# A change to a kernel

A Trainium2 kernel in raw Bass. Each change is traced through the code before it is run; then its result is given, and at the end why.

## The inputs

From the reference program:

~~~python
D_MODEL = 1024
BATCH = 1
SEQ = 512
DEPTH = 1
D_MIX = D_MODEL
D_LRU = D_MIX // 2
LRU_HEADS = 8
LRU_HEAD_DIM = D_LRU // LRU_HEADS
CONV_WIDTH = 4
LRU_C = 8.0
D_GLA = D_MIX - D_LRU
GLA_HEADS = 4
GLA_DV = D_GLA // GLA_HEADS
GLA_DK = GLA_DV // 2
GLA_GATE_RANK = 16
GLA_GATE_NORM = 16.0
GLA_CHUNK = 64
N_GROUPS = 4
EXPERTS_PER_GROUP = 8
N_EXPERTS = N_GROUPS * EXPERTS_PER_GROUP
TOP_K = 2
D_EXPERT = D_MODEL // 2
MOE_BLOCK = 256
D_IN_PROJ = 2 * D_LRU + 2 * GLA_HEADS * GLA_DK + 2 * D_GLA + GLA_GATE_RANK
EPS = 1e-6
NORM_EPS = 1e-6
PLE_DIM = 256
RW_HEADS = 8
RW_HEAD_DIM = 64
RW_WIDTH = RW_HEADS * RW_HEAD_DIM
RW_DECAY_LORA = 64
RW_ICLR_LORA = 64
RW_GATE_LORA = 128
RW_GN_EPS = 64e-5
RW_COLS = 3 * RW_WIDTH + 2 * RW_DECAY_LORA + 2 * RW_ICLR_LORA + RW_GATE_LORA
MLA_HEADS = 8
MLA_NOPE_DIM = 64
MLA_ROPE_DIM = 32
MLA_V_DIM = 64
MLA_QK_DIM = MLA_NOPE_DIM + MLA_ROPE_DIM
MLA_Q_RANK = 256
MLA_KV_RANK = 128
MLA_WIDTH = MLA_HEADS * MLA_V_DIM
Q_BLOCK = 128
def setup_inputs(seed=0):
    out = dict(first_inputs(seed))
    for name, value in second_inputs(seed + 1).items():
        if name != "x":
            out[name + "_2"] = value
    return out
def setup_inputs(seed=0):
    import zlib
    import numpy as np
    out = dict(_drawn_inputs(seed))
    spreads = {}
    factors = {'lru_br': 3.781,
     'gla_ba': 4.517,
     'b_coarse': 4.339,
     'b_fine': 3.286,
     'rw_w2_2': 23.03,
     'rw_a0_2': 3.059,
     'rw_gn_b_2': 22.791,
     'mla_g_qa_2': 7.237,
     'mla_g_kva_2': 2.732,
     'g_ple_2': 20.593,
     'rw_gn_w_2': 4.167}
    for name, (base, spread) in spreads.items():
        noise = np.random.default_rng([zlib.crc32(name.encode()), seed]).standard_normal(out[name].shape)
        drawn = base * np.exp(spread * noise) if base else spread * noise
        out[name] = __import__('jax').numpy.asarray(drawn.astype(out[name].dtype))
    for name, factor in factors.items():
        out[name] = (out[name] * factor).astype(out[name].dtype)
    return out
~~~

## The kernel

This version passes the check below. Parts that the changes do not touch are left out, as marked.

~~~python
import numpy as np
import concourse.bass as bass
from concourse import mybir
F32 = mybir.dt.float32
I32 = mybir.dt.int32
U32 = mybir.dt.uint32
ALU = mybir.AluOpType
ACT = mybir.ActivationFunctionType
AX = mybir.AxisListType.X
P = 128
T = 512
NT = 4
D = 1024
KD = 8
# ... lines 15 to 18 left out
NB = NE + NOV
NR = 9
RW = 2048
# ... lines 22 to 25 left out
class Engine:
    def __init__(self, sem, chain):
        self.sem, self.chain, self.items, self.last = sem, chain, [], None
# ... lines 29 to 35 left out
    def op(self, fn, *waits):
        self.wait(*waits)
        if self.chain:
            self.wait(self.last)
        t = Tok(self.sem)
        self.items.append((fn, t))
        self.last = t
        return t
    def dma(self, fn, lane, *waits):
        self.wait(*waits)
        t = lane.next()
        self.items.append((fn, t))
        return t
# ... lines 49 to 52 left out
    def begin(self, sem, flag):
# ... lines 54 to 59 left out
        self.main = (self.sem, self.last)
        self.sem = sem
        self.sems.append(sem)
    def end(self):
        self.items.append(("end", None))
        self.sem, self.last = self.main
# ... lines 66 to 71 left out
    def emit(self, e):
        own = {id(s) for s in self.sems}
        seen, before, cond = {}, {}, None
        regs, nreg = {}, 0
        def run(items, seen, form):
            for fn, t in items:
                if fn is None:
                    if seen.get(id(t.sem), 0) < t.val:
# ... lines 80 to 117 left out
class Lane:
    def __init__(self, sem):
        self.sem, self.n = sem, 0
    def next(self):
        self.n += 16
        t = Tok(self.sem, self.n)
        t.used = True
        return t
class Bank:
    def __init__(self, t):
        self.t, self.free = t, []
class Slot:
    def __init__(self, view, lane):
        self.view, self.lane, self.free, self.tok = view, lane, [], None
# ... lines 132 to 134 left out
def program(nc, I, out, stop=None):
    dbg = {}
    xbuf = nc.dram_tensor("xbuf", (T, D), F32, kind="Internal").ap()
    ybuf = nc.dram_tensor("ybuf", (NB * CAP, D), F32, kind="Internal").ap()
    top = [0]
# ... lines 140 to 142 left out
    banks = [Bank(t) for t in pst]
    PE = Engine(nc.alloc_semaphore("s_pe"), False)
    V = Engine(nc.alloc_semaphore("s_dve"), True)
    S = Engine(nc.alloc_semaphore("s_act"), True)
    G = Engine(nc.alloc_semaphore("s_pool"), True)
    SP = Engine(nc.alloc_semaphore("s_sp"), False)
    nlane = [0]
    lanes = []
    def lane(end=True):
        nlane[0] += 1
        ln = Lane(nc.alloc_semaphore(f"s_d{nlane[0]}"))
        if end:
            lanes.append(ln)
        return ln
    def alloc(*dims, parts=P):
        n = int(np.prod(dims))
        a = top[0]
        top[0] += n
        assert top[0] <= free_words, (top[0], free_words)
        return view(a, *dims, parts=parts)
# ... lines 163 to 172 left out
    def tt(E, o, a, b, op, *w):
        return E.op(lambda e: e.tensor_tensor(o, a, b, op), *w)
# ... lines 175 to 178 left out
    def stt(o, a, s, b, op0, op1, *w):
        return V.op(lambda e: e.scalar_tensor_tensor(out=o, in0=a, scalar=s, in1=b, op0=op0, op1=op1), *w)
# ... lines 181 to 184 left out
    def rcp(o, a, *w):
        return V.op(lambda e: e.reciprocal(o, a), *w)
    def act(o, a, f, *w, scale=1.0, bias=None, acc=None):
        kw = {}
        if bias is not None:
            kw["bias"] = bias
        if acc is not None:
            kw["accum_out"] = acc
        return S.op(lambda e: e.activation(o, a, f, scale=scale, **kw), *w)
    def mset(E, o, c, *w):
        return E.op(lambda e: e.memset(o, c), *w)
    def mm(o, l, r, start, stop_, *w):
        return PE.op(lambda e: e.matmul(o, l, r, start=start, stop=stop_), *w)
    def mma(o, l, r, start, stop_, *w):
        return PE.op(lambda e: e.matmul(o, l, r, start=start, stop=stop_, skip_group_check=True), *w)
    def tr(o, a, idn, *w):
        return PE.op(lambda e: e.transpose(o, a, idn), *w)
# ... lines 202 to 206 left out
    def barrier():
        last = [E.last for E in (PE, V, S, G)]
        for E in (PE, V, S, G):
            E.wait(*last)
        for b in banks:
            b.free = []
    def finish():
        SP.wait(*[Tok(ln.sem, ln.n) for ln in lanes if ln.n])
        for E in (PE, V, S, G, SP):
            E.number()
        with nc.Block() as block:
            @block.sync
            def _(e):
                SP.emit(e)
            @block.tensor
            def _(e):
                PE.emit(e)
            @block.vector
            def _(e):
                V.emit(e)
            @block.scalar
            def _(e):
                S.emit(e)
            @block.gpsimd
            def _(e):
                G.emit(e)
        return dbg
    slots = [Slot(alloc(RW), lane()) for _ in range(NR)]
    ring_pos = [0]
    def fetch(src, a, b):
        s = slots[ring_pos[0] % NR]
        assert ring_pos[0] < NR or s.free
        ring_pos[0] += 1
        v = s.view[:, 0:a * b].rearrange("p (a b) -> p a b", b=b)
        s.tok = SP.dma(lambda e: e.dma_start(v, src), s.lane, *s.free)
        s.free = []
        return s, v
    def cols(w, c0, n):
        return w[:, c0:c0 + n].rearrange("(j p) n -> p j n", p=P)
    ident = alloc(P)
# ... lines 247 to 259 left out
    epsc, onec, gnc = zcol[:, 0:1], zcol[:, 1:2], zcol[:, 2:3]
# ... lines 261 to 267 left out
    def columns(names, E):
        at, n = {}, 0
        for nm, c in names:
# ... lines 271 to 275 left out
        for nm, c in names:
            tok = E.dma(lambda e, nm=nm, c=c: e.dma_start(rt[at[nm]:at[nm] + c, :], rows(nm, c)), ln)
# ... lines 278 to 286 left out
    SP.wait(t_first)
# ... lines 288 to 290 left out
        x_t.append(S.dma(lambda e, t=t: e.dma_start(x[:, t, :], xr[:, t, :]), l_x[t], t_first))
    C2, turn_c2, _ = columns([("g_mix_2", 8), ("rw_mu_2", 15), ("rw_w0_2", 8), ("rw_a0_2", 8), ("rw_k_k_2", 4),
                        ("rw_k_a_2", 4), ("rw_r_k_2", 4), ("mla_g_qa_2", 2), ("mla_g_kva_2", 1),
                           ("g_ple_2", 8)], G)
    arena0 = None
    ss = alloc(NT)
    rs = alloc(NT)
    gt1 = alloc(D)
    gt2 = alloc(D)
# ... lines 300 to 306 left out
    def stats(junk, *w):
        for t in range(NT):
            act(junk, x[:, t, :], ACT.Square, *w, acc=ss[:, t:t + 1])
        a = act(rs[:, :], ss[:, :], ACT.Sqrt, scale=1.0 / D, bias=epsc)
        return rcp(rs[:, :], rs[:, :], a)
# ... lines 312 to 315 left out
    def turn(dst, src, tsrc, scale, bias, *w):
        for j in range(KD):
# ... lines 318 to 326 left out
            else:
                e = act(dst[:, j, :], b.t[:, :], ACT.Identity, tk, *w, scale=scale[:, j:j + 1],
                        bias=(bias[:, j:j + 1] if bias is not None else 0.0))
# ... lines 330 to 332 left out
    top[0] = arena0
    hT = alloc(KD, T)
# ... lines 335 to 356 left out
        b.free = [e]
# ... lines 358 to 366 left out
        b2.free = [e]
        return e
    def mod_rows(dst, which, b, b2):
        e = mod_row(which, b)
        for n in range(2):
# ... lines 372 to 375 left out
            e2 = tt(V, dst[:, n * 512:(n + 1) * 512], dst[:, n * 512:(n + 1) * 512], b2.t[:, :], ALU.add, tk, t_gt)
            b2.free = [e2]
        return e2
    def proj_T(b, w, c, t_w, *free, src=None, kd=KD, m=P, off=0):
        for k in range(kd):
            tk = mm(b.t[off:off + m, :], w[:, k, c:c + m], (hT if src is None else src)[:, k, :], k == 0, k == kd - 1,
                    *(list(t_w) + list(b.free) + list(free) if k == 0 else []))
        return tk
    top[0] = mark1
# ... lines 385 to 429 left out
    junk = hT.rearrange("p a b -> p (a b)")[:, 0:D]
    S.wait(*x_t)
    V.wait(*x_t)
    t_rs = stats(junk, t_const)
# ... lines 434 to 439 left out
        dbg.update(hT=hT)
# ... lines 441 to 446 left out
        tk = proj_T(banks[i], w, (i % 2) * P, [s.tok, *t_hT])
# ... lines 448 to 452 left out
    for i in range(4):
# ... lines 454 to 457 left out
        b.free = [t1]
# ... lines 459 to 465 left out
        b1, b2 = banks[4 + 2 * (i % 2)], banks[5 + 2 * (i % 2)]
        t1 = mm(b1.t[:, :], WR[:, i, :], xc[:, i, :], True, True, t_xc, t_wr, *b1.free)
        t2 = mm(b2.t[:, :], WI[:, i, :], xc[:, i, :], True, True, *b2.free)
        a1 = act(gr[:, i, :], b1.t[:, :], ACT.Sigmoid, t1, bias=C1["lru_br"][:, i:i + 1])
        a2 = act(gi[:, i, :], b2.t[:, :], ACT.Sigmoid, t2, bias=C1["lru_bi"][:, i:i + 1])
        b1.free, b2.free = [a1], [a2]
# ... lines 472 to 479 left out
        banks[i].free = [t_ge]
# ... lines 481 to 488 left out
        V.op(lambda e, i=i: e.tensor_tensor_scan(xc[:, i, :], gr[:, i, :], gi[:, i, :], 0.0, ALU.mult, ALU.add))
# ... lines 490 to 498 left out
        dbg.update(cat=cat, hT=hT)
        return finish()
    barrier()
    top[0] = mark1
# ... lines 503 to 511 left out
    top[0] = lg_end
    wr = view(arena0 + 8192, KD, 36)
# ... lines 514 to 517 left out
    t_wr2 = S.dma(lambda e: e.dma_start(brow[:, 4:36], I["b_fine"][0].partition_broadcast(P)), l_misc)
# ... lines 519 to 522 left out
    og = [alloc(4, P) for _ in range(2)]
# ... lines 524 to 531 left out
    tk = proj_T(b, wlr, 0, [t_wr], m=16)
    t1 = cp(V, lrT[0:16, :], b.t[0:16, :], tk)
    b.free = [t1]
    for i in range(2):
        b = banks[1 + i]
        tk = mm(b.t[:, :], wa2[0:16, i * P:(i + 1) * P], lrT[0:16, :], True, True, t1)
        t2 = ts(V, ls[:, i, :], b.t[:, :], C1["gla_ba"][:, i:i + 1], None, ALU.add, None, tk)
        b.free = [t2]
    stt(em[:, :, :], ls[:, :, :], -1.0, ls[:, :, :], ALU.mult, ALU.min)
    act(em[:, :, :], em[:, :, :], ACT.Exp, V.last)
    a1 = act(em[:, :, :], em[:, :, :], ACT.Ln, bias=onec)
    stt(ls[:, :, :], ls[:, :, :], 0.0, em[:, :, :], ALU.min, ALU.subtract, a1)
    for i in range(2):
        V.op(lambda e, i=i: e.tensor_tensor_scan(em[:, i, :], rmask, ls[:, i, :], 0.0, ALU.mult, ALU.add))
# ... lines 546 to 551 left out
    sq_, wq = fetch(cols(win, 1024, 256), KD, 256)
# ... lines 553 to 555 left out
        tk = proj_T(b, wq, i * P, [sq_.tok])
        e = stt(qd[:, i, :], b.t[:, :], 0.125, eb[:, i, :], ALU.mult, ALU.mult, tk, t_em)
        b.free = [e]
    sq_.free = [tk]
    for i in range(2):
        b = banks[5 + i]
        tk = proj_T(b, wk, i * P, [sk_.tok])
        tt(V, ki[:, i, :], b.t[:, :], em[:, i, :], ALU.mult, tk, t_ls)
        t_ke = tt(V, ke[:, i, :], b.t[:, :], ls[:, i, :], ALU.mult)
        b.free = [t_ke]
    sk_.free = [tk]
# ... lines 567 to 576 left out
        for s, _ in ws:
# ... lines 578 to 585 left out
        G.dma(lambda e, i=i, n=n: e.dma_start(
            ybuf[(NE + i) * CAP:(NE + i + n) * CAP, :].rearrange("(t p) d -> p t d", p=P), x[:, 0:n, :]), l_z, t_gg)
# ... lines 588 to 590 left out
    for t in range(NT):
        b = banks[3 + t % 2]
        for i in range(2):
            tk = tr(b.t[:, i * P:(i + 1) * P], ke[:, i, t * P:(t + 1) * P], ident, t_ke, *(b.free if i == 0 else []))
        t_kt = act(ket[:, t, :], b.t[:, 0:256], ACT.Copy, tk)
        b.free = [t_kt]
    t_st = mset(V, st[:, 0, :, :], 0.0)
    for c in range(7):
# ... lines 599 to 604 left out
        for i in range(2):
            t_st = stt(st[:, c + 1, i, :], st[:, c, i, :], eb[:, i, c * 64 + 63:c * 64 + 64],
                       b.t[:, i * P:(i + 1) * P], ALU.mult, ALU.add, tk)
        b.free = [t_st]
    tog = {}
    ggh = gg.rearrange("p t (i q e) -> p t q i e", q=2, e=P)
    for t in range(NT):
        sTt, ogt = sT[t % 2], og[t % 2]
# ... lines 613 to 622 left out
        for q in range(2):
# ... lines 624 to 633 left out
            a1 = act(ogt[:, 2 * q:2 * q + 2, :], b.t[:, 0:256].rearrange("p (h c) -> p h c", c=P), ACT.Copy, tk, *war)
# ... lines 635 to 637 left out
        a2 = act(hst[:, 1, :], hst[:, 0, :], ACT.Sqrt, V.last, scale=1.0 / P, bias=epsc)
        rcp(hst[:, 1, :], hst[:, 1, :], a2)
# ... lines 640 to 643 left out
        for h in range(4):
            tk = tr(b.t[:, h * P:(h + 1) * P], ogt[:, 2 * (h % 2) + h // 2, :], ident, t1, *(b.free if h == 0 else []))
        tog[t] = tk
        t_cat = act(cat[:, 4:8, t * P:(t + 1) * P], b.t[:, :].rearrange("p (h c) -> p h c", c=P), ACT.Copy, tk)
        b.free = [t_cat]
    t_catv = V.last
    V.wait(t_zf)
    h2T = view(arena0, KD, T)
    h2 = view(mark1 + 4096, NT, D)
    xnb = [st.rearrange("p c i e -> p (c i e)")[:, i * D:(i + 1) * D] for i in range(2)]
# ... lines 654 to 660 stand in the diff
            b = banks[n]
            for k in range(KD):
                tk = mm(b.t[:, 0:256], cat[:, k, t * P:(t + 1) * P], w[:, k, :], k == 0, k == KD - 1, s.tok, t_cat, t_catv,
                        *(b.free if k == 0 else []))
            s.free = [tk]
            e = tt(V, tmp[n % 2][:, 0:256], b.t[:, 0:256], gt1[:, n * 256:(n + 1) * 256], ALU.mult, tk)
            b.free = [e]
            e = tt(V, x[:, t, n * 256:(n + 1) * 256], x[:, t, n * 256:(n + 1) * 256], tmp[n % 2][:, 0:256], ALU.add)
        act(xnb[t % 2], x[:, t, :], ACT.Square, e, *f_xnb.get(t - 2, []), acc=ss[:, t:t + 1])
        a = act(rs[:, t:t + 1], ss[:, t:t + 1], ACT.Sqrt, scale=1.0 / D, bias=epsc)
        r = rcp(rs[:, t:t + 1], rs[:, t:t + 1], a)
        t_xnb[t] = act(xnb[t % 2], x[:, t, :], ACT.Copy, r, scale=rs[:, t:t + 1])
    def mix_turn(t):
        for n in range(2):
            b = banks[4 + n]
            for j in range(4):
                tk = tr(b.t[:, j * P:(j + 1) * P], xnb[t % 2][:, (4 * n + j) * P:(4 * n + j + 1) * P], ident, t_xnb[t],
                        *(b.free if j == 0 else []))
            o = h2T[:, 4 * n:4 * n + 4, t * P:(t + 1) * P]
            e = tt(V, o, b.t[:, :].rearrange("p (a b) -> p a b", b=P),
                   bc(modc[:, 3, 4 * n:4 * n + 4].unsqueeze(2), [P, 4, P]), ALU.mult, tk)
            b.free = [e]
# ... lines 683 to 690 stand in the diff
            a = act(h2[:, t, n * 512:(n + 1) * 512], b.t[:, :], ACT.Copy, tk)
            b.free = [a]
        t_h2.append(a)
    for t in range(NT + 2):
        if t < NT:
            mix_out(t)
# ... lines 697 to 700 left out
    l_sc = lane()
    t_hb = G.dma(lambda e: e.dma_start(xbuf.rearrange("(t p) d -> p t d", p=P), h2[:, :, :]), l_sc, *t_h2)
    if stop == "mix1":
        dbg.update(x=x, cat=cat)
        return finish()
    barrier()
    top[0] = arena0 + 8192 + (KD + 1) * 36
# ... lines 708 to 735 left out
    src = alloc(NB).bitcast(U32)
    moe_end = top[0]
# ... lines 738 to 741 left out
    ohs = alloc(8, P)
    ohb = alloc(8, NB)
    G.op(lambda e: e.iota(io4, [[1, 4]], base=0, channel_multiplier=0, allow_small_or_imprecise_dtypes=True))
    G.op(lambda e: e.iota(io32, [[1, NE]], base=0, channel_multiplier=0, allow_small_or_imprecise_dtypes=True))
# ... lines 746 to 756 stand in the diff
    co, fi = lgt[:, :, 0:4], lgt[:, :, 4:36].rearrange("p t (g e) -> p t e g", g=4)
    cmx, csm, gid, pg, dl, el = (sm[:, i, :] for i in range(6))
    cex = sm[:, 6:10, :].rearrange("p a b -> p (a b)").rearrange("p (t g) -> p t g", g=4)
    ctm = sm[:, 10:14, :].rearrange("p a b -> p (a b)").rearrange("p (t g) -> p t g", g=4)
# ... lines 761 to 764 left out
    a1 = act(ctm, cex, ACT.Exp, V.last)
    red(csm, ctm, ALU.add, a1)
    rcp(pg, csm)
    ts(V, ctm, cex, 0.0, -16.0, ALU.is_equal, ALU.mult)
    tt(V, ctm, ctm, bc(io4.unsqueeze(1), [P, NT, 4]), ALU.add, t_io)
# ... lines 770 to 776 left out
        V.op(lambda e, t=t: e.max(m8[:, t, :], f8[:, t, :]))
        V.op(lambda e, t=t: e.max_index(i8[:, t, :], m8[:, t, :], f8[:, t, :]))
    tt(V, dl, m8[:, :, 1], m8[:, :, 0], ALU.subtract)
    a1 = act(el, dl, ACT.Exp, V.last)
    ts(V, dl, el, 1.0, None, ALU.add, None, a1)
    rcp(dl, dl)
    tt(V, wts[:, 0, :], dl, pg, ALU.mult)
    tt(V, wts[:, 1, :], wts[:, 0, :], el, ALU.mult)
    for k, Mk in ((0, M1), (1, M2)):
        cp(V, rk[:, k, :], i8[:, :, k])
        stt(rk[:, k, :], gid, 8.0, rk[:, k, :], ALU.mult, ALU.add)
# ... lines 788 to 790 left out
    for t in range(NT + 1):
        for u in range(min(t + 1, NT)):
            tk = mm(b.t[:, t * NE:(t + 1) * NE], ltri if u == t else ones, M12[:, u, :], u == 0, u == min(t, NT - 1), t_M,
# ... lines 794 to 797 left out
    b.free = [e]
    ts(V, xe, c_, float(CAP), None, ALU.is_gt, None)
    for i in range(2, T // CAP):
        stt(xe, c_, float(i * CAP), xe, ALU.is_gt, ALU.add)
# ... lines 802 to 804 left out
    for k, Mk in ((0, M1), (1, M2)):
# ... lines 806 to 816 left out
        for i in range(2, T // CAP):
            stt(f_, r, float(i * CAP), f_, ALU.is_ge, ALU.add)
# ... lines 819 to 830 left out
    b.free = [t_src]
# ... lines 832 to 843 left out
        dbg.update(dsf=dsf, wts=wts)
        return finish()
    barrier()
    top[0] = arena0
# ... lines 848 to 853 left out
    top[0] = moe_end
# ... lines 855 to 913 left out
        s.tok = G.dma(lambda e: e.indirect_dma_start(
            s.view, None, m.rearrange("r (h c) -> (r h) c", c=RW),
            bass.IndirectOffsetOnAxis(ov2[n][:, blk - NE:blk - NE + 1], 0)), s.lane, t_any, *s.free)
        s.free = []
# ... lines 918 to 943 left out
        a1 = pair(S, blk, gated(512), gated(256), tg, *f_hs.get(blk - 2, []))
        B_g.free = [a1]
        e = pair(V, blk, upped(512), upped(256), a1, tk, *f_hh.get(blk - 2, []))
        B_u.free = [e]
# ... lines 948 to 962 left out
        B_h.free = [e]
# ... lines 964 to 1005 left out
    barrier()
    for E, nm in zip(four, ("pe", "dve", "act", "pool")):
        E.wait(t_any, t_zf)
        E.begin(nc.alloc_semaphore(f"s_ov_{nm}"), anyov[0:1, 0:1])
# ... lines 1010 to 1014 left out
    barrier()
    top[0] = arena0
    hT = alloc(KD, T)
    yml = alloc(4, T)
    keep = top[0]
    top[0] = moe_end
# ... lines 1021 to 1023 left out
    acc = [alloc(D) for _ in range(2)]
# ... lines 1025 to 1027 left out
    junk = alloc(D)
# ... lines 1029 to 1038 left out
        a1 = act(ac, ys[t % 2][0], ACT.Copy, ty[0], f_acc.get(t - 2), scale=wts[:, 0, t:t + 1])
# ... lines 1040 to 1045 left out
        a1 = act(rs2[:, n, t:t + 1], ss2[:, n, t:t + 1], ACT.Sqrt, scale=1.0 / D, bias=epsc)
# ... lines 1047 to 1052 left out
        a1 = act(xn[:, t, :], x[:, t, :], ACT.Copy, r, scale=rs2[:, 1, t:t + 1])
# ... lines 1054 to 1070 left out
        dbg.update(x=x)
        return finish()
    l_sx = lane()
    yx = ybuf[0:T, :].rearrange("(t p) d -> p t d", p=P)
    t_spill = SP.dma(lambda e: e.dma_start(yx, x[:, :, :]), l_sx, t_x2[NT - 1])
    if stop == "h2":
        dbg.update(hT=hT)
        return finish()
    barrier()
    top[0] = keep
    w2in = I["w_in_2"][0]
# ... lines 1082 to 1124 left out
        a1 = act(o, o, ACT.Sin, V.last)
# ... lines 1126 to 1142 left out
        a1 = act(cqs[:, i, :], cq[:, i, :], ACT.Square, e)
        b.free = [e]
# ... lines 1145 to 1147 left out
    b2 = banks[4]
    t2 = mm(b2.t[:, :], ones, cqs[:, 2, :], True, True)
    act(crs[:, 0, :], b.t[:, :], ACT.Sqrt, t1, scale=1.0 / 256, bias=epsc)
    a1 = act(crs[:, 1, :], b2.t[:, :], ACT.Sqrt, t2, scale=1.0 / 128, bias=epsc)
    b.free = b2.free = [a1]
# ... lines 1153 to 1156 left out
    sq_, wq = fetch(I["mla_w_qup_2"][0].rearrange("(j p) n -> p j n", p=P), 2, 768)
# ... lines 1158 to 1162 left out
    b, b2 = banks[5], banks[6]
# ... lines 1164 to 1166 left out
    b.free = b2.free = [e]
    for h in range(8):
        t_kr = cp(G, kT[R, h, :], krp[R, :], e)
    for h in range(8):
        b, b2 = banks[2 * (h % 3)], banks[2 * (h % 3) + 1]
# ... lines 1172 to 1175 left out
        a1 = act(qT[0:64, h, :], b.t[0:64, :], ACT.Copy, t1)
        t_q = rope(qT[R, h, :], b.t[R, :], b2.t[R, :], t1, t2, rt[h % 2][R, :])
        b.free, b2.free = [a1, t_q], [t_q]
        t_qa = a1
    sq_.free = [t2, t_wqr]
# ... lines 1181 to 1184 left out
        b.free = [t_k]
# ... lines 1186 to 1190 left out
        b.free = [t_vm]
    skv.free = [t1]
    barrier()
    SCALE = 96.0 ** -0.5
    top[0] = keep
# ... lines 1196 to 1203 left out
        tk = mm(b.t[:, :], qT[0:96, h, t * P:(t + 1) * P], kT[0:96, h, :], True, True, *b.free)
# ... lines 1205 to 1207 left out
        a1 = act(pr[u % 4], b.t[:, :], ACT.Exp, e, *f_pr.get(u - 4, []), scale=SCALE, bias=c[:, 1, :], acc=c[:, 2, :])
        b.free = [a1]
# ... lines 1210 to 1220 left out
        a1 = act(pT[u % 2][:, :, :], b.t[:, :].rearrange("p (a b) -> p a b", b=P), ACT.Copy, tk, *f_pT.get(u - 2, []))
        b.free = [a1]
# ... lines 1223 to 1245 left out
        dbg.update(yml=yml)
        return finish()
    V.wait(t_spill)
    S.wait(t_spill)
    G.wait(t_spill)
    barrier()
    top[0] = keep
# ... lines 1253 to 1264 left out
    id2 = alloc(64)
# ... lines 1266 to 1278 left out
    for n, nm in ((0, "rw_gn_w_2"), (1, "rw_gn_b_2")):
# ... lines 1280 to 1322 left out
        tk = proj_T(b, w, (i % 2) * P, [s.tok])
        s.free = [tk]
        a1 = act(up[i % 2][:, 1:T + 1], b.t[:, :], ACT.Copy, tk, t_up0, *f_up.get(i - 2, []))
        a2 = act(u1[i % 2], b.t[:, :], ACT.Copy, scale=muc[:, 0, i:i + 1])
        b.free = [a2]
# ... lines 1328 to 1338 left out
        a1 = act(o, kk[:, i, :], ACT.Square, V.last, *f_up.get(13 + i % 2, []))
        tk = mm(b.t[:, :], bdf, o, True, True, a1, t_mk, *b.free)
        a1 = act(o, b.t[:, :], ACT.Sqrt, tk)
        b.free = [a1]
# ... lines 1343 to 1358 left out
        dbg.update(rT=rT, kk=kk, lw=lw, Vp=Vp)
        return finish()
    barrier()
    top[0] = passes
# ... lines 1363 to 1381 left out
        r.S = Sst if d == 0 else alloc(4, 64)
        r.banks, r.nb = banks[4 * d:4 * d + 4], 0
# ... lines 1384 to 1394 left out
    def pair_mm(o, l, r, start, stop_, *w):
        for p in range(2):
            q = slice(p * 64, p * 64 + 64)
            tk = mma(o[q], l[q], r[q], start, stop_, *w)
        return tk
    t_of = {}
    def half_pass(r, d, hf, first):
# ... lines 1402 to 1406 left out
        tok = slice(hf * 256, hf * 256 + 256)
# ... lines 1408 to 1410 left out
        for dst, lo, ws, bias in ((t1_, 0, w2s, "rw_w0_2"), (Bt, 1, a2s, "rw_a0_2")):
            for n in range(2):
# ... lines 1413 to 1416 left out
                for i in (2 * n, 2 * n + 1):
                    a2 = act(dst[:, i, :], b.t[:, (i % 2) * 256:(i % 2) * 256 + 256], ACT.Sigmoid, tk, *used,
                             bias=C2[bias][:, d * 4 + i:d * 4 + i + 1])
# ... lines 1420 to 1434 left out
        a1 = act(Kt[:, :, :], c_in[:, :, :], ACT.Exp, scale=KAPPA)
        yield
        last = 63 if d == 0 else 0
# ... lines 1438 to 1449 left out
        def products(dst, l, rr_, mask, *w):
            for n in range(2):
# ... lines 1452 to 1459 left out
                src = b.t[:, :].rearrange("p (u s) -> p u s", s=64)
# ... lines 1461 to 1490 left out
        b.free = [e]
# ... lines 1492 to 1520 left out
        for _ in range(3):
            yield
        for lv in (4, 5):
# ... lines 1524 to 1533 left out
            for n in range(2):
# ... lines 1535 to 1538 left out
                if lv < 5:
                    b2 = bank()
# ... lines 1541 to 1554 left out
        free = (V.last, PE.last)
        for _ in products(LakT, Kt, At, mS, *free):
            yield
        for _ in products(LrbT, Bt, Rt, mI, *free):
            yield
        for t_L in products(LrkT, Kt, Rt, mI, *free):
            yield
# ... lines 1562 to 1564 left out
        for n, cl in enumerate(range(4) if d == 0 else range(3, -1, -1)):
# ... lines 1566 to 1568 left out
            def quad(b, l, rr, first_, *w):
                for h in range(4):
                    tk = pair_mm(b.t[:, h * 64:h * 64 + 64], l(h), rr(h), first_ and h == 0, False,
# ... lines 1572 to 1577 left out
            yield
# ... lines 1579 to 1584 left out
            yield
# ... lines 1586 to 1592 left out
            if first:
                e = act(oo, bo.t[:, 0:256], ACT.Copy, tko)
# ... lines 1595 to 1598 left out
            yield
        r.t_S = t_S
    def direction(d):
        for n, hf in enumerate((0, 1) if d == 0 else (1, 0)):
            yield from half_pass(streams[d], d, hf, n == 0)
    runs = [direction(0), direction(1)]
    for _ in range(LAG):
        next(runs[0])
    while runs:
        for g in list(runs):
            if next(g, 0) == 0:
                runs.remove(g)
    for s in spare:
        s.free = [PE.last, V.last, S.last]
    barrier()
    if stop == "rwscan":
        dbg.update(Of=Of)
        return finish()
    top[0] = passes
    og = alloc(32, 64)
    sq = alloc(32, 64)
    yrw = alloc(4, T)
    gst = alloc(4, 32)
# ... lines 1622 to 1627 stand in the diff
    tt(V, sq[:, :, :], og[:, :, :], og[:, :, :], ALU.mult)
    red(gst[:, 1, :], sq[:, :, :], ALU.add)
    a1 = act(gst[:, 2, :], gst[:, 1, :], ACT.Sqrt, V.last, scale=1.0 / 64, bias=gnc)
    rcp(gst[:, 2, :], gst[:, 2, :], a1)
    tt(V, og[:, :, :], og[:, :, :], b32(gst[:, 2, :]), ALU.mult)
    ogc = og.rearrange("p (c h) v -> p c (h v)", h=4)
    sqc = sq.rearrange("p (c h) v -> p c (h v)", h=4)
    gwf = gwb.rearrange("p n h v -> p n (h v)")
    tt(V, ogc, ogc, bc(gwf[:, 0, :].unsqueeze(1), [P, 8, 256]), ALU.mult)
# ... lines 1637 to 1642 stand in the diff
        f = (c % 2) * 256
        for p in range(2):
            q = slice(p * 64, p * 64 + 64)
            tk = mma(b.t[q, f:f + 256].rearrange("p (h v) -> p h v", v=64), lw[:, 2, c * 64:c * 64 + 64], g2v[:, p, :, :],
# ... lines 1647 to 1701 stand in the diff
    NS = NT * P
    UN = NT * 8
    h3 = alloc(NT, D)
    skT = alloc(16, P)
    h3T = [alloc(KD, P) for _ in range(2)]
# ... lines 1707 to 1713 stand in the diff
    W1 = alloc(16, 16)
    sc = alloc(2, 16)
    ix = alloc(2, 16).bitcast(U32)
    ixf = alloc(2, 16)
    tmp = alloc(256)
# ... lines 1719 to 1724 left out
    idx = [alloc(P).bitcast(U32) for _ in range(2)]
    gate = [alloc(8, 16) for _ in range(2)]
    dot = [alloc(GS) for _ in range(2)]
    wgt = [alloc(GS) for _ in range(2)]
# ... lines 1729 to 1753 stand in the diff
        t, h = divmod(m, 8)
        hx = h3T[t % 2]
        if h == 0:
            ev = []
# ... lines 1758 to 1764 stand in the diff
                b.free = [ev[-1]]
            t_hT[t] = ev
        s, w = wq[h]
        b = banks[4]
        for c in range(2):
            for k in range(KD):
                tk = mm(b.t[:, c * P:(c + 1) * P], w[:, k, c * P:(c + 1) * P], hx[:, k, :], k == 0, k == KD - 1, s.tok, *t_hT[t],
                        *(b.free if c + k == 0 else []))
        f_hT[t] = tk
        if t == NT - 1:
            s.free = [tk]
        q = qh[m % 2]
        a1 = act(q[:, :, :], b.t[:, 0:256].rearrange("p (c n) -> p c n", n=P), ACT.Copy, tk, f_qh.get(m - 2))
        b.free = [a1]
        b = banks[5]
        for c in range(2):
            tk = mm(b.t[:, c * P:(c + 1) * P], q[:, c, :], skT[:, 2 * h + c, :], True, True, a1, t_skT,
                    *(b.free if c == 0 else []))
        f_qh[m] = tk
        t_sS[m] = act(sS[m % NSU][:, :, :], b.t[:, 0:256].rearrange("p (c n) -> p c n", n=P), ACT.Copy, tk, f_sS.get(m - NSU))
        b.free = [t_sS[m]]
    def top16(vals, ids, src, *w):
        n = src.shape[1]
        V.op(lambda e: e.max(vals[:, 0:8], src), *w)
        V.op(lambda e: e.max_index(ids[:, 0:8], vals[:, 0:8], src))
        V.op(lambda e: e.match_replace(tmp[:, 0:n], vals[:, 0:8], src, NEG))
        V.op(lambda e: e.max(vals[:, 8:16], tmp[:, 0:n]))
        return V.op(lambda e: e.max_index(ids[:, 8:16], vals[:, 8:16], tmp[:, 0:n]))
    def choose(m):
        t, h = divmod(m, 8)
        sv = sS[m % NSU]
        gt_ = gate[t % 2][:, h, :]
        wf = W1.rearrange("p a b -> p (a b)")
        st = {}
        def keys(c):
            f_sS[m] = top16(sc[:, c, :], ix[:, c, :], sv[:, c, :], t_sS[m])
        def cands():
            cp(V, ixf[:, :, :], ix[:, :, :])
            tt(V, W1[:, :, :], bc(sc[:, 0, :].unsqueeze(2), [P, 16, 16]), bc(sc[:, 1, :].unsqueeze(1), [P, 16, 16]), ALU.add)
        def best():
            top16(tp, ps, wf)
            e = ts(V, gt_, tp, tp[:, 0:1], None, ALU.subtract, None, *f_gate.get(t - 2, []))
            st["e"] = act(gt_, gt_, ACT.Exp, e, acc=gsm)
        def places():
            V.op(lambda e: e.tensor_scalar(pq[:, 0, :], ps, 4, None, ALU.logical_shift_right))
            V.op(lambda e: e.tensor_scalar(pq[:, 1, :], ps, 15, None, ALU.bitwise_and))
            cp(V, pqf[:, :, :], pq[:, :, :])
        def pick(c):
            tt(V, W1[:, :, :], bc(pqf[:, c, :].unsqueeze(2), [P, 16, 16]), bc(io16.unsqueeze(1), [P, 16, 16]), ALU.is_equal, t_io)
            tt(V, W1[:, :, :], W1[:, :, :], bc(ixf[:, c, :].unsqueeze(1), [P, 16, 16]), ALU.mult)
            red(g12[:, c, :], W1[:, :, :], ALU.add)
        def ids():
            stt(g12[:, 0, :], g12[:, 0, :], 128.0, g12[:, 1, :], ALU.mult, ALU.add)
            t_idx[m] = cp(V, idx[t % 2][:, h * 16:h * 16 + 16], g12[:, 0, :], *f_idx.get(t - 2, []))
# ... lines 1819 to 1829 stand in the diff
    ple = {}
    def ple_load():
        ple["w"] = [fetch(cols(I["w_ple_gate_2"][0], n * 256, 256), KD, 256) for n in range(4)]
        ple["p"] = fetch(I["w_ple_proj_2"][0].rearrange("(j p) n -> p j n", p=P), 2, D)
        sa, sb, sd = (wq[h][0] for h in (5, 6, 7))
        ple["hT"] = sa.view[:, 0:D].rearrange("p (a b) -> p a b", b=P)
        ple["xn"] = sa.view[:, D:2 * D]
        ple["pT"] = sb.view[:, 0:D].rearrange("p (a b) -> p a b", b=T)
        gf = sb.view[:, D:2 * D]
        pin = sd.view[:, 0:D].rearrange("p (a b) -> p a b", b=256)
        ple["sg"] = [sd.view[:, D + i * 256:D + i * 256 + 256] for i in range(2)]
        ple["gf"] = gf
        fr = sa.free + sb.free + sd.free
        S.dma(lambda e: e.dma_start(pin[:, :, :], I["p_2"][0, 0].rearrange("(t p) d -> p t d", p=P)), l_p, *fr)
        ple["t"] = S.dma(lambda e: e.dma_start(gf, I["g_final_2"].partition_broadcast(P)), l_p)
        ple["pin"], ple["fr"] = pin, fr
    def ple_p():
        for j in range(2):
            b = banks[6 + j]
            for t in range(NT):
                tk = tr(b.t[:, t * P:(t + 1) * P], ple["pin"][:, t, j * P:(j + 1) * P], ident, ple["t"],
                        *(b.free if t == 0 else []))
            ple["t_pT"] = act(ple["pT"][:, j, :], b.t[:, :], ACT.Copy, tk)
            b.free = [ple["t_pT"]]
    t_acc = {}
    def tile_stats(t, *w):
        act(ple["junk"], x[:, t, :], ACT.Square, *w, acc=ssp[:, t:t + 1])
        a = act(rsp[:, t:t + 1], ssp[:, t:t + 1], ACT.Sqrt, scale=1.0 / D, bias=epsc)
        return rcp(rsp[:, t:t + 1], rsp[:, t:t + 1], a)
    l_o = lane()
    nple = [0]
    def ple_tile(t):
        ple["junk"] = ple["xn"]
        tile_stats(t, t_acc[t], *ple["fr"], PE.last)
        t_xn = ts(V, ple["xn"], x[:, t, :], rsp[:, t:t + 1], None, ALU.mult, None)
        yield
        ev = []
        for n in range(2):
            b = banks[6 + n]
            for j in range(4):
                tk = tr(b.t[:, j * P:(j + 1) * P], ple["xn"][:, (4 * n + j) * P:(4 * n + j + 1) * P], ident, t_xn,
                        *(b.free if j == 0 else []))
            ev.append((b, tk))
        yield
        hv = ple["hT"]
        for n, (b, tk) in enumerate(ev):
# ... lines 1876 to 1878 left out
        yield
        for n in range(4):
# ... lines 1881 to 1883 left out
            sg = ple["sg"][nple[0] % 2]
            nple[0] += 1
            for k in range(KD):
                tk = mm(b.t[:, 0:256], hv[:, k, :], w[:, k, :], k == 0, k == KD - 1, s.tok, t_h, *(b.free if k == 0 else []))
            for k in range(2):
                tk2 = mm(b.t[:, 256:512], ple["pT"][:, k, t * P:(t + 1) * P], wp[:, k, n * 256:(n + 1) * 256], k == 0, k == 1,
                         sp_.tok, ple["t_pT"])
            yield
            a1 = act(sg, b.t[:, 0:256], ACT.Sigmoid, tk2, V.last)
            e = tt(V, sg, sg, b.t[:, 256:512], ALU.mult, a1)
            b.free = [e]
            o = x[:, t, n * 256:(n + 1) * 256]
            e = tt(V, o, o, sg, ALU.add)
            yield
        tile_stats(t, e, PE.last)
        e = stt(x[:, t, :], x[:, t, :], rsp[:, t:t + 1], ple["gf"], ALU.mult, ALU.mult, ple["t"])
        SP.dma(lambda e: e.dma_start(out[0].rearrange("(t p) d -> p t d", p=P)[:, t, :], x[:, t, :]), l_o, e)
# ... lines 1901 to 1909 stand in the diff
            ub[n % NU], None, I["peer_u_2"][0], bass.IndirectOffsetOnAxis(idx[t % 2][:, k:k + 1], 0)), l_u[n % NU],
            t_idx[n // 16], *f_u[n - NU])
    def gather_v(n):
        t, k = divmod(n, P)
        t_v[n] = G.dma(lambda e: e.indirect_dma_start(
            vb[n % NV], None, I["peer_v_2"][0], bass.IndirectOffsetOnAxis(idx[t % 2][:, k:k + 1], 0)), l_v[n % NV],
            t_idx[n // 16], *f_v[n - NV])
        f_idx[t] = [t_v[n]]
    todo = []
    acts = {}
    plan = None
# ... lines 1921 to 1926 stand in the diff
        for t in range(NT):
            yield from ple_tile(t)
    for g in range(NS // GS + 1):
        if g == PLE0:
# ... lines 1931 to 1933 left out
        next(during, None)
        if g % 2 == 0 and g // 2 + NSU < UN:
            scores(g // 2 + NSU)
        if g:
            for i in range(GS):
                n = (g - 1) * GS + i
                t, k = divmod(n, P)
                for m in range(2):
                    b = banks[2 * (t % 2) + m]
                    t_y = mm(b.t[:, :], dg[n % 14], vb[n % NV][:, m * 512:(m + 1) * 512], k == 0, k == P - 1, acts[n],
                             t_v[n], *(b.free if k == 0 else []))
                f_v[n] = [t_y]
# ... lines 1946 to 1952 stand in the diff
                n = g * GS + i
                e = V.op(lambda e, n=n, i=i, t=t, d_=d_: e.tensor_tensor_reduce(
# ... lines 1955 to 1961 stand in the diff
                    next(during, None)
            a1 = act(w_, d_, ACT.Gelu, e, *f_wgt.get(g - 2, []))
            f_dot[g] = [a1]
            k0 = g * GS % P
            e = tt(V, w_, w_, gate[t % 2].rearrange("p h k -> p (h k)")[:, k0:k0 + GS], ALU.mult, a1, t_gate[g // 2])
            f_gate[t] = [e]
            for i in range(GS):
                n = g * GS + i
                a1 = act(dg[n % 14], ident, ACT.Copy, e, *f_dg.get(n - 14, []), scale=w_[:, i:i + 1])
                acts[n] = a1
            f_wgt[g] = [a1]
# ... lines 1973 to 1979 stand in the diff
            for m in range(2):
                b = banks[2 * (t % 2) + m]
                o = x[:, t, m * 512:(m + 1) * 512]
                e = tt(V, o, o, b.t[:, :], ALU.add, t_y)
                b.free = [e]
            t_acc[t] = e
        next(during, None)
    for _ in plan:
        pass
    return finish()
_INS = [
# ... lines 1991 to 1994 left out
    "mla_w_qup_2", "mla_g_kva_2", "mla_w_kvup_2", "w_br_rwkv_2", "w_br_mla_2", "w_out_2", "g_ffn_2",
    "peer_w_q_2", "peer_sub_keys_2", "peer_u_2", "peer_v_2", "g_ple_2", "w_ple_gate_2", "w_ple_proj_2",
    "g_final_2",
]
def build(inputs, stop=None):
# ... lines 2000 to 2002 left out
    for name in _INS:
        a = np.ascontiguousarray(inputs[name])
        arrays[f"in_{name}"] = a
        aps[name] = nc.dram_tensor(f"in_{name}", a.shape, mybir.dt.from_np(a.dtype), kind="ExternalInput").ap()
    arrays["rope_inv"] = rope_frequencies()
    aps["rope_inv"] = nc.dram_tensor("rope_inv", (1, 32), F32, kind="ExternalInput").ap()
    out = nc.dram_tensor("out_0", (1, T, D), F32, kind="ExternalOutput").ap()
    dbg = program(nc, aps, out, stop)
    return nc, arrays, dbg
def kernel(**inputs):
    from concourse.bass_utils import run_bass_kernel_spmd as run
    nc, arrays, _ = build(inputs)
    r = run(nc, [arrays], core_ids=[0])
    return r.results[0]["out_0"]
~~~

## The check

Each version is built for the chip and then run in the instruction-level simulator with its race detector on. The run must end, and the outputs must be finite and agree with the reference within bounds. A version can fail by a data race, a semaphore race, a deadlock, NaN or inf, wrong values, a read of memory that it has not written, or a refusal by the build. The simulator fills memory that was never written with NaN and refuses most reads of bytes that still belong to an earlier tile. The race detector takes semaphore waits and drains, with what follows from them, as order. Queue order serves between TensorE's matmuls and transposes, except in the row-tile case below; on another engine it does not order a compute instruction's write after an earlier compute instruction's read, whatever the distance. It also counts as data races, when nothing orders them, two engines on one PSUM bank and 32-partition quadrant, reads included; two matmuls from different row tiles of one tiling mode into one bank and quadrant; and two Pool instructions in which different Q7 cores both read or both write the same 16 partitions, the cores being counted from each operand's start partition. A wait on an engine's compute instruction covers its earlier compute instructions. Most reads of SBUF or PSUM bytes last written under another tensor's name are refused, padding included.

## Change 1, to the kernel above

~~~diff
--- before.py
+++ after.py
@@ -654,7 +654,7 @@
     tmp = [sT[0].rearrange("p a b -> p (a b)"), sT[1].rearrange("p a b -> p (a b)")]
     wo = [fetch(cols(I["w_out"][0], n * 256, 256), KD, 256) for n in range(4)]
     t_xt, t_xnb, t_h2c, t_h2 = {}, {}, {}, []
-    f_xnb = {}
+    f_xnb, lg_tok = {}, []
     def mix_out(t):
         for n in range(4):
             s, w = wo[n]
@@ -683,8 +683,12 @@
             t_h2c[t] = tt(V, o, o, bc(modc[:, 2, 4 * n:4 * n + 4].unsqueeze(2), [P, 4, P]), ALU.add)
         f_xnb[t] = [tk]
     def mix_back(t):
+        for k in range(KD):
+            t_lg = mm(banks[7].t[:, t * 36:(t + 1) * 36], h2T[:, k, t * P:(t + 1) * P], wr[:, k, :], k == 0, k == KD - 1,
+                      t_wr2, t_h2c[t], *(banks[7].free if t + k == 0 else []))
+        lg_tok.append(t_lg)
         for n in range(2):
-            b = banks[6 + n]
+            b = banks[6]
             for j in range(4):
                 tk = tr(b.t[:, j * P:(j + 1) * P], h2T[:, 4 * n + j, t * P:(t + 1) * P], ident, t_h2c[t],
                         *(b.free if j == 0 else []))
@@ -746,11 +750,8 @@
     G.op(lambda e: e.iota(ioov, [[1, 8]], base=0, channel_multiplier=0, allow_small_or_imprecise_dtypes=True))
     G.op(lambda e: e.iota(iop, [[1, P]], base=0, channel_multiplier=0, allow_small_or_imprecise_dtypes=True))
     t_io = G.op(lambda e: e.iota(pio, [[0, 1]], base=0, channel_multiplier=1, allow_small_or_imprecise_dtypes=True))
-    b = banks[0]
-    for t in range(NT):
-        for k in range(KD):
-            tk = mm(b.t[:, t * 36:(t + 1) * 36], h2T[:, k, t * P:(t + 1) * P], wr[:, k, :], k == 0, k == KD - 1,
-                    t_wr2, *(b.free if t + k == 0 else []))
+    b = banks[7]
+    tk = lg_tok[-1]
     e = tt(V, lgt[:, :, :], b.t[:, 0:NT * 36].rearrange("p (t n) -> p t n", n=36), bc(brow.unsqueeze(1), [P, NT, 36]),
            ALU.add, tk, t_wr2)
     b.free = [e]
@@ -1622,6 +1623,36 @@
     Ov = Of.rearrange("p c h v -> p (c h) v")
     def b32(col):
         return bc(col.unsqueeze(2), [P, 32, 64])
+    mrg = alloc(KD, T)
+    sg = [alloc(T) for _ in range(2)]
+    mt = [alloc(T) for _ in range(2)]
+    def branch(q, nm, src, add):
+        for n in range(KD):
+            if n % 4 == 0:
+                wb, wbv = fetch(cols(I[nm][0], n * P, 512), 4, 512)
+            if n % 2 == 0:
+                wg, wgv = fetch(cols(w2in, 2336 + q * D + n * P, 256), KD, 256)
+            b, b2 = banks[4 + 2 * (n % 2)], banks[5 + 2 * (n % 2)]
+            tk = proj_T(b, wgv, (n % 2) * P, [wg.tok])
+            wg.free = [tk]
+            a1 = act(sg[n % 2], b.t[:, :], ACT.Sigmoid, tk, f_sg.get(n % 2))
+            b.free = [a1]
+            tk = proj_T(b2, wbv, (n % 4) * P, [wb.tok, t_yrw] if add else [wb.tok], src=src, kd=4)
+            wb.free = [tk]
+            if add:
+                e = tt(V, mt[n % 2], sg[n % 2], b2.t[:, :], ALU.mult, tk, a1)
+                f_sg[n % 2] = e
+                e2 = tt(V, mrg[:, n, :], mrg[:, n, :], mt[n % 2], ALU.add)
+                t_mrg.append(e2)
+            else:
+                e = tt(V, mrg[:, n, :], sg[n % 2], b2.t[:, :], ALU.mult, tk, a1)
+                f_sg[n % 2] = e
+            b2.free = [e]
+            yield
+    f_sg, t_mrg = {}, []
+    first_half = branch(1, "w_br_mla_2", yml, False)
+    for _ in range(2):
+        next(first_half)
     red(gst[:, 0, :], Ov, ALU.add)
     ts(V, gst[:, 0, :], gst[:, 0, :], 1.0 / 64, None, ALU.mult, None)
     tt(V, og[:, :, :], Ov, b32(gst[:, 0, :]), ALU.subtract)
@@ -1637,6 +1668,8 @@
     tt(V, ogc, ogc, bc(gwf[:, 1, :].unsqueeze(1), [P, 8, 256]), ALU.add)
     tt(V, sq[:, :, :], Vp.rearrange("p c h v -> p (c h) v"), b32(bon.rearrange("p c h -> p (c h)")), ALU.mult)
     t_o = tt(V, og[:, :, :], og[:, :, :], sq[:, :, :], ALU.add)
+    for _ in first_half:
+        pass
     g2v = g2s.rearrange("p (h q v) -> p q h v", q=2, v=64)
     for c in range(8):
         b = banks[(c // 2) % 2]
@@ -1647,55 +1680,22 @@
                      True, True, *(b.free if c % 2 == 0 and p == 0 else []))
         if c % 2:
             o = og[:, (c - 1) * 4:(c + 1) * 4, :].rearrange("p u v -> p (u v)")
-            e = tt(V, o, o, b.t[:, :], ALU.mult, tk)
+            e = t_gated = tt(V, o, o, b.t[:, :], ALU.mult, tk)
             b.free = [e]
     for h in range(4):
-        b = banks[2 + h]
+        b = banks[h]
         for c in range(8):
-            tk = pair_mm(b.t[:, c * 64:c * 64 + 64], og[:, c * 4 + h, :], id2, True, True, e)
+            tk = pair_mm(b.t[:, c * 64:c * 64 + 64], og[:, c * 4 + h, :], id2, True, True, e, *(b.free if c == 0 else []))
         t_yrw = act(yrw[:, h, :], b.t[:, :], ACT.Copy, tk)
         b.free = [t_yrw]
     if stop == "rwkv":
         dbg.update(yrw=yrw)
         return finish()
-    barrier()
-    top[0] = top[0]
-    mrg = alloc(KD, T)
-    sg = [alloc(T) for _ in range(2)]
-    mt = [alloc(T) for _ in range(2)]
     l_rx = lane()
-    t_rx = SP.dma(lambda e: e.dma_start(x[:, :, :], yx), l_rx, V.last, t_spill)
-    for n in range(KD):
-        if n % 4 == 0:
-            wb = [fetch(cols(I[nm][0], n * P, 512), 4, 512) for nm in ("w_br_rwkv_2", "w_br_mla_2")]
-        if n % 2 == 0:
-            wg_ = [fetch(cols(w2in, 2336 + q * D + n * P, 256), KD, 256) for q in range(2)]
-        for q in range(2):
-            b, b2 = banks[2 * q + (n % 2) * 4], banks[2 * q + 1 + (n % 2) * 4]
-            tk = proj_T(b, wg_[q][1], (n % 2) * P, [wg_[q][0].tok])
-            wg_[q][0].free = [tk]
-            a1 = act(sg[q], b.t[:, :], ACT.Sigmoid, tk, V.last)
-            b.free = [a1]
-            s, w = wb[q]
-            tk = proj_T(b2, w, (n % 4) * P, [s.tok], src=(yrw, yml)[q], kd=4)
-            s.free = [tk]
-            e = tt(V, mt[q], sg[q], b2.t[:, :], ALU.mult, tk, a1)
-            b2.free = [e]
-        t_mrg = tt(V, mrg[:, n, :], mt[0], mt[1], ALU.add)
-    for n in range(4):
-        s, w = fetch(cols(I["w_out_2"][0], n * 256, 256), KD, 256)
-        for t in range(NT):
-            b = banks[t]
-            for k in range(KD):
-                tk = mm(b.t[:, 0:256], mrg[:, k, t * P:(t + 1) * P], w[:, k, :], k == 0, k == KD - 1, s.tok, t_mrg,
-                        *(b.free if k == 0 else []))
-            e = tt(V, x[:, t, n * 256:(n + 1) * 256], x[:, t, n * 256:(n + 1) * 256], b.t[:, 0:256], ALU.add, tk, t_rx)
-            b.free = [e]
-        s.free = [tk]
-    if stop == "mix2":
-        dbg.update(x=x, hT=hT, yml=yml, yrw=yrw, mrg=mrg)
-        return finish()
-    barrier()
+    t_rx = SP.dma(lambda e: e.dma_start(x[:, :, :], yx), l_rx, t_o, t_gated, t_spill)
+    for _ in branch(0, "w_br_rwkv_2", yrw, True):
+        pass
+    t_hdone = PE.last
     top[0] = arena0
     GS, NU, NV, NSU = 8, 8, 9, 6
     NG = P // GS
@@ -1707,7 +1707,7 @@
     sS = [alloc(2, P) for _ in range(NSU)]
     dg = [alloc(P) for _ in range(14)]
     ub = [alloc(D) for _ in range(NU)]
-    vslot = slots[(ring_pos[0] + 8) % NR]
+    vslot = slots[(ring_pos[0] + 3) % NR]
     vb = [alloc(D) for _ in range(6)] + [vslot.view[:, 0:D], vslot.view[:, D:2 * D], gt1]
     skn = mem[0:P, top[0] - 8 * D:top[0] - 6 * D].rearrange("p (a b) -> p a b", b=P)
     qh = [alloc(2, P) for _ in range(2)]
@@ -1729,25 +1729,39 @@
     io16 = alloc(16)
     ssp = alloc(NT)
     rsp = alloc(NT)
-    g3, junk = gt1, gt2
     l_u = [lane() for _ in range(NU)]
     l_v = [lane() for _ in range(NV)]
+    NEG = -3.0e38
+    g3, junk = gt1, gt2
     l_p = lane()
-    NEG = -3.0e38
-    t_io = G.op(lambda e: e.iota(io16, [[1, 16]], base=0, channel_multiplier=0, allow_small_or_imprecise_dtypes=True))
-    S.dma(lambda e: e.dma_start(g3, I["g_ffn_2"][0].partition_broadcast(P)), l_p)
-    t_sk = S.dma(lambda e: e.dma_start(skn[:, :, :], I["peer_sub_keys_2"][0].rearrange("h c k d -> k (h c) d")), l_p)
-    wq = [fetch(cols(I["peer_w_q_2"][0], h * 256, 256), KD, 256) for h in range(8)]
-    ring_pos[0] += 1
-    t_rs = stats(junk)
-    for t in range(NT):
-        t_h3 = stt(h3[:, t, :], x[:, t, :], rs[:, t:t + 1], g3, ALU.mult, ALU.mult, t_sk, t_rs)
-    for n in range(4):
-        b = banks[n]
-        for j in range(4):
-            tk_sk = tr(b.t[:, j * P:(j + 1) * P], skn[:, 4 * n + j, :], ident, t_sk)
-        t_skT = act(skT[:, 4 * n:4 * n + 4, :], b.t[:, :].rearrange("p (a b) -> p a b", b=P), ACT.Copy, tk_sk)
-        b.free = [t_skT]
+    t_io = G.op(lambda e: e.iota(io16, [[1, 16]], base=0, channel_multiplier=0, allow_small_or_imprecise_dtypes=True), *t_mrg)
+    t_g3 = S.dma(lambda e: e.dma_start(g3, I["g_ffn_2"][0].partition_broadcast(P)), l_p, t_gated)
+    t_sk = S.dma(lambda e: e.dma_start(skn[:, :, :], I["peer_sub_keys_2"][0].rearrange("h c k d -> k (h c) d")), lane(), t_hdone)
+    wo = [fetch(cols(I["w_out_2"][0], n * 256, 256), KD, 256) for n in range(4)]
+    wq = [fetch(cols(I["peer_w_q_2"][0], h * 256, 256), KD, 256) for h in range(5)]
+    t_h3 = {}
+    def mix_out(t):
+        for n in range(4):
+            s, w = wo[n]
+            b = banks[n]
+            for k in range(KD):
+                tk = mm(b.t[:, 0:256], mrg[:, k, t * P:(t + 1) * P], w[:, k, :], k == 0, k == KD - 1, s.tok, *t_mrg,
+                        *(b.free if k == 0 else []))
+            s.free = [tk]
+            e = tt(V, x[:, t, n * 256:(n + 1) * 256], x[:, t, n * 256:(n + 1) * 256], b.t[:, 0:256], ALU.add, tk, t_rx)
+            b.free = [e]
+        act(junk, x[:, t, :], ACT.Square, e, t_gated, acc=ss[:, t:t + 1])
+        a = act(rs[:, t:t + 1], ss[:, t:t + 1], ACT.Sqrt, scale=1.0 / D, bias=epsc)
+        r = rcp(rs[:, t:t + 1], rs[:, t:t + 1], a)
+        t_h3[t] = stt(h3[:, t, :], x[:, t, :], rs[:, t:t + 1], g3, ALU.mult, ALU.mult, t_g3, r, t_hdone)
+    def turn_keys():
+        for n in range(4):
+            b = banks[6 + n % 2]
+            for j in range(4):
+                tk = tr(b.t[:, j * P:(j + 1) * P], skn[:, 4 * n + j, :], ident, t_sk, *(b.free if j == 0 else []))
+            t = act(skT[:, 4 * n:4 * n + 4, :], b.t[:, :].rearrange("p (a b) -> p a b", b=P), ACT.Copy, tk)
+            b.free = [t]
+        return tk, t
     t_hT, f_hT, f_qh, t_sS, f_sS = {}, {}, {}, {}, {}
     t_idx, t_gate, f_idx, f_gate = {}, {}, {}, {}
     def scores(m):
@@ -1758,7 +1772,7 @@
             for n in range(2):
                 b = banks[6 + n]
                 for j in range(4):
-                    tk = tr(b.t[:, j * P:(j + 1) * P], h3[:, t, (4 * n + j) * P:(4 * n + j + 1) * P], ident, t_h3,
+                    tk = tr(b.t[:, j * P:(j + 1) * P], h3[:, t, (4 * n + j) * P:(4 * n + j + 1) * P], ident, t_h3[t],
                             *(b.free if j == 0 else []))
                 ev.append(act(hx[:, 4 * n:4 * n + 4, :], b.t[:, :].rearrange("p (a b) -> p a b", b=P), ACT.Copy, tk,
                               f_hT.get(t - 2)))
@@ -1819,11 +1833,21 @@
             rcp(gsm, gsm, st["e"])
             t_gate[m] = ts(V, gt_, gt_, gsm, None, ALU.mult, None)
         return [lambda: keys(0), lambda: keys(1), cands, best, places, lambda: pick(0), lambda: pick(1), ids]
-    for m in range(NSU):
+    mix_out(0)
+    tk_sk, t_skT = turn_keys()
+    mix_out(1)
+    scores(0)
+    for f in choose(0):
+        f()
+    mix_out(2)
+    scores(1)
+    mix_out(3)
+    t_mixed = PE.last
+    wq += [fetch(cols(I["peer_w_q_2"][0], h * 256, 256), KD, 256) for h in range(5, 8)]
+    f_vs = vslot.free
+    ring_pos[0] += 1
+    for m in range(2, NSU):
         scores(m)
-    for m in range(2):
-        for f in choose(m):
-            f()
     if stop == "topk":
         dbg.update(idx=idx[0], gate=gate[0])
         return finish()
@@ -1901,9 +1925,9 @@
         yield
     t_u, t_v, f_u, f_v, f_dot, f_wgt, f_dg = {}, {}, {}, {}, {}, {}, {}
     for i in range(NU):
-        f_u[i - NU] = [tk_sk]
+        f_u[i - NU] = [tk_sk, *t_mrg]
     for i in range(NV):
-        f_v[i - NV] = [t_h3]
+        f_v[i - NV] = [t_mixed, *(f_vs if i in (6, 7) else []), *(t_h3.values() if i == 8 else [])]
     def gather_u(n):
         t, k = divmod(n, P)
         t_u[n] = G.dma(lambda e: e.indirect_dma_start(
@@ -1921,6 +1945,8 @@
     PLE0 = 2 * (UN - NSU)
     for n in range(GS):
         gather_u(n)
+    for n in range(GS):
+        gather_v(n)
     def ple_all():
         ple_p()
         yield
@@ -1946,7 +1972,11 @@
                 f_dg[n] = [t_y]
         if g < NS // GS:
             t = g * GS // P
-            if g % 2 == 0 and g // 2 + 2 < UN:
+            if g == 0:
+                todo = choose(1)
+            elif g == 1:
+                todo = choose(2)
+            elif g % 2 == 0 and g // 2 + 2 < UN:
                 todo = choose(g // 2 + 2)
             d_, w_ = dot[g % 2], wgt[g % 2]
             for i in range(GS):
@@ -1955,7 +1985,7 @@
                     out=junk, in0=ub[n % NU], in1=h3[:, t, :], scale=1.0, scalar=0.0, op0=ALU.mult, op1=ALU.add,
                     accum_out=d_[:, i:i + 1]), t_u[n], *f_dot.get(g - 2, []))
                 f_u[n] = [e]
-                if todo and i % 2:
+                if todo and (i % 2 or g < 2):
                     todo.pop(0)()
                 if i == GS // 2:
                     next(during, None)
@@ -1973,7 +2003,7 @@
             if (g + 1) * GS < NS:
                 for i in range(GS):
                     gather_u((g + 1) * GS + i)
-            for i in range(GS):
+            for i in range(GS if g else 0):
                 gather_v(g * GS + i)
         if g and g % NG == 0:
             t = g // NG - 1
~~~

### Trace

1. Hunks in order.
   - Mix 1: router logits move into `mix_back`, on `banks[7]`; the h2 turn-back uses only `banks[6]`. The router phase reads `lg_tok[-1]`.
   - After the scan: `mrg`, `sg`, `mt` are allocated early. `branch(1)` runs before and after the group norm, on banks 4 to 7.
   - The yrw turn uses banks 0 to 3. Two barriers go, the x reload waits on `t_o, t_gated`, and `branch(0)` follows.
   - PEER: `vslot` index 8 becomes 3, `t_g3` and `t_sk` get separate lanes, `mix_out`/`turn_keys` are added, and `wq` is fetched as 5+3.
   - Gather loop: `f_u`, `f_v` change, `gather_v(0..7)` is issued early, and the choose schedule shifts.

2. Do the logits have their operands? Each group reads `h2T[:, k, t*P:...]` and waits `t_h2c[t]`, the last V write for that tile; V is chained, so both halves are covered. `wr` has the same `t_wr2` wait as the removed loop. h2T spans arena0 to +4096, wr starts at +8192.

3. Can the four groups in bank 7 spoil each other? At t=0 columns 0..35 run k=0..7; at t=1 `start` clears bits for the bank, but group 0 has already stopped. The Trainium skill's PSUM page says only bits, not data, are cleared. Bank 6 transposes go elsewhere. At t=3 columns 108..143 finish; V reads with `tk = lg_tok[-1]`, and the skill's TensorE page puts matmul completion in program order.

4. Bank 6 alone: n=0 transposes, S copies, `b.free=[a]`; n=1 waits that token at j=0. The loop is serial, not racy.

5. First half of `branch(1)`. n=0: banks 4,5; n=1: 6,7; n=2: 4,5 again with `b.free=[a1]` and `b2.free=[e]`. `sg[n%2]` is rewritten only after `f_sg.get(n%2)`, the V read two trips before. hT and yml lie below `keep` and nothing prints a write to them until PEER. Space: og, sq, yrw, gst, mrg, sg, mt is the same sequence and size as before.

6. Fetches of `branch(1)` are now ahead of the x reload in the SP queue, so they can overwrite ring slots during the group norm. Does the norm read a slot? Spare slots are released by `s.free = [PE.last, V.last, S.last]` right after the scan, which declares their use ended there. Which tensors the slots held is in lines left out. The printed norm reads Of, gwb, Vp, bon, and g2s/lw; no printed line puts these in a ring slot.

7. The yrw turn. Gate products use banks 0,1 and leave `b.free=[e]`. Turn h=0,1 now takes these banks with `b.free` at c=0, and every `pair_mm` waits `e`. Banks 2,3 were cleared by the post-scan barrier. Row halves write partitions 0-63 and 64-127, so two row tiles do not meet in one quadrant.

8. The x reload: waits `t_o`, `t_gated`, `t_spill`. Could the x region still be read as scan storage? V's reads precede `t_gated`; `t_gated` waits the c=7 product, and that covers the PE reads of lw and g2s. The later PE reads are og, id2 and, in `branch(0)`, hT, yrw and the weights in ring slots. og and yrw come from `passes`, id2 from an `alloc` after `keep`. `gt1` and `gt2` are written after `t_gated` for the same reason.

9. `branch(0)`: yrw read waits `t_yrw`, the last chained S copy. V multiplies into `mt`, then adds to `mrg`; V is chained. `t_mrg` is a list of eight tokens, each use starred.

10. Ring, with R the position before the branches. The branches take R..R+11. `vslot=(R+12+3)%9`, the slot of `wo[3]`. wo takes R+12..R+15, wq[0..4] R+16..R+20, wq[5..7] R+21..R+23 (the slots of wo[0..2]), then one is skipped: R+24 equals R+15 modulo 9. The late three are fetched after `mix_out(3)` sets their `free`. `f_vs` is read then too, holding the last PE read of wo[3]. The PLE fetches start at R+25, the slot of wq[0]. The count closes.

11. Overlays from arena0: h3 0..4096, skT ..6144, h3T ..8192, sS ..9728, dg ..11520, ub ..19712, vb ..25856, qh ..26368, then the small ones. h3 covers hT: its write waits `t_hdone`, the last PE read in `branch(0)`. skT covers yml: the S copy follows a later transpose. hx, qh and W1 writes follow PE work that waited on `*t_mrg`.

12. Where is mrg, still read by `mix_out(1..3)`? It is at passes+6272, and `passes` is in lines left out. skn is 17664..19712, equal to ub[6] and ub[7]; its load waits only `t_hdone`. ub gathers wait `tk_sk, *t_mrg`, not `t_mixed`. These hold if mrg starts at 19712 or above and ends by 25856. vb, which would then cover mrg, does wait `t_mixed`. The layout cannot be fixed from the printed lines; it remains the main exposure.

13. `t_g3` waits 16 on `l_p`. The later `l_p` loads wait `fr`, PE tokens of the last scores, ordered after V consumed `t_g3`. skn has its own lane, so no shared count is ambiguous.

14. `mix_out` n=0..3 uses banks 0 to 3, each first matmul waiting `b.free`; `turn_keys` uses 6,7,6,7 with frees; scores uses 4 to 7. The x add waits `t_rx`. The square waits `e`; `rcp` waits the sqrt; h3 waits `t_g3, r`. V's later junk writes follow r of tile 3, so S's square is done.

15. Gather schedule. `gather_v(0..7)` uses f_v[-9..-2], all set. At g=1 `gather_v(8..15)` uses f_v[-1], f_v[0..6], and the PE loop at g=1 has set 0..7. vb[8] is gt1: f_v[-1] includes the t_h3 values. At g=0 the skip avoids issuing 0..7 twice.

16. Choose schedule: g=0 pops eight items of `choose(1)`, so `t_idx[1]` exists for gather_u(16) at g=1. g=1 completes `choose(2)`; g=2,3 do `choose(3)`, due at g=5 for n=48. scores(6) needs f_sS[0]; scores(7) at g=2 needs f_sS[1]; scores(8) at g=4 needs f_sS[2]. All are set. The last trips keep the old rule, with PLE0 unchanged at 52.

17. Deadlock: SP holds the last three wq fetches behind `mix_out(3)`, and nothing that mix_out needs is queued after them. G's iota waits on V tokens already traced. Every printed wait names an earlier token in trace order, so no cycle appears.

18. No printed line gives a fault. The riskiest access is the skn load and the ub gathers near mrg while `mix_out(1..3)` reads it; `t_mixed` on vb closes only the part that vb covers, and the rest depends on the unseen `passes`. If that placement were wrong, a race or wrong values would follow. The expectation is that the version passes.

Verdict before the run: it passes the check (chance of passing: 79 in 100).

### Result

The version passed the check.

## Why change 1 passed

A near version failed with a semaphore race:

~~~text
SemaphoreRace: DVE (I-16444) waits for semaphore $180 s_d72 >= 16, which can be met by Activation (I-22522) (incremented it to 16) and also by Activation (I-22524) (incremented it to 32): on hardware the wait may pass after either.
~~~

From that version to this one:

~~~diff
--- before.py
+++ after.py
@@ -1737,5 +1737,5 @@
     t_io = G.op(lambda e: e.iota(io16, [[1, 16]], base=0, channel_multiplier=0, allow_small_or_imprecise_dtypes=True), *t_mrg)
     t_g3 = S.dma(lambda e: e.dma_start(g3, I["g_ffn_2"][0].partition_broadcast(P)), l_p, t_gated)
-    t_sk = S.dma(lambda e: e.dma_start(skn[:, :, :], I["peer_sub_keys_2"][0].rearrange("h c k d -> k (h c) d")), l_p, t_hdone)
+    t_sk = S.dma(lambda e: e.dma_start(skn[:, :, :], I["peer_sub_keys_2"][0].rearrange("h c k d -> k (h c) d")), lane(), t_hdone)
     wo = [fetch(cols(I["w_out_2"][0], n * 256, 256), KD, 256) for n in range(4)]
     wq = [fetch(cols(I["peer_w_q_2"][0], h * 256, 256), KD, 256) for h in range(5)]
~~~

The easiest place to break is the count that `t_h3[t] = stt(..., t_g3, r, t_hdone)` waits for. `t_g3` is the first DMA on `l_p`, so DVE waits for 16. The key load was on `l_p` too in the near version and waited only `t_hdone`, a PE token. Nothing placed it after the DVE wait, or after the completion of the `g3` load.

The near run reports DVE waiting for `s_d72 >= 16`, met by Activation I-22522 (to 16) and I-22524 (to 32). These are likely the loads of `g3` and `skn`. The code and the message fit the rule for two DMAs on one semaphore: a DMA's increment that a wait did not count must be ordered after the wait or after the increments that the wait counted. The skill's DMA page gives the chip side: engines of two DMAs in flight on one semaphore fill each other's count, so 16 need not mean that `g3` has landed.

The passing version puts `skn` on its own `lane()`, so `tk_sk` waits on another semaphore. The kernel before the change shared `l_p` safely, because `stt` waited `t_sk`, the full 32. The later `l_p` loads wait `*fr`, tokens of the last score matmuls, which follow DVE's use of `t_g3`.

The trace in hindsight. The forecast was right. Step 13 decided it: it names the separate lane and orders the later `l_p` loads behind DVE's use of `t_g3`. It is brief and does not say that a shared lane would have raced. The ring count in step 10, the overlay sums in step 11 and the gather and choose counts in steps 15 and 16 recount correctly.

Steps 6 and 12 rested on left-out lines: what the ring slots held after the scan, and where `passes` puts `mrg`. The pass settles both for the checker, with no reported race or wrong value; the layout itself stays unprinted.

To carry over. When a change makes a consumer wait on an earlier DMA of a lane instead of the last one, check that every later DMA on that semaphore is ordered after the wait or after the completion of the DMAs that the wait counts, or has its own semaphore.
